# A change to a kernel

A Trainium2 kernel in Tile. Each change is traced through the code before it is run; then its result is given, and at the end why.

## The inputs

From the reference program:

~~~python
D_MODEL = 1024
BATCH = 1
SEQ = 1024
DEPTH = 1
DEC_BATCH = 8
DEC_SEQ = 4
PAST_LEN = 8192
PAGE_SIZE = 128
D_MIX = 2 * D_MODEL
POOL_WIDTH = D_MIX // 4
POOL_WINDOWS = (2, 4, 8, 16)
POOL_GROUPS = len(POOL_WINDOWS)
POOL_GDIM = POOL_WIDTH // POOL_GROUPS
POOL_BUF = max(POOL_WINDOWS) - 1
SSD_WIDTH = D_MIX // 2
SSD_HEAD_DIM = 64
SSD_HEADS = SSD_WIDTH // SSD_HEAD_DIM
SSD_GROUPS = 2
SSD_HPG = SSD_HEADS // SSD_GROUPS
SSD_STATE = 128
SSD_CHUNK = 128
SSD_GN = SSD_GROUPS * SSD_STATE
SSD_CONV_DIM = SSD_WIDTH + 2 * SSD_GN
CONV_WIDTH = 4
LRU_WIDTH = D_MIX // 4
LRU_HEADS = 8
LRU_HDIM = LRU_WIDTH // LRU_HEADS
LRU_C = 8.0
N_MEM = 256
MEM_HEADS = 4
MEM_HDIM = D_MODEL // MEM_HEADS
D_FF = -(-8 * D_MODEL // (3 * 256)) * 256
EPS = 1e-6
OFF_POOL = 0
OFF_Z = OFF_POOL + POOL_WIDTH
OFF_XBC = OFF_Z + SSD_WIDTH
OFF_DT = OFF_XBC + SSD_CONV_DIM
OFF_GATE = OFF_DT + SSD_HEADS
OFF_LRU = OFF_GATE + LRU_WIDTH
N_IN = OFF_LRU + LRU_WIDTH
F32 = jnp.float32
~~~

The reference program's inputs, by name, type and shape:

~~~text
x_prompt: float32 [1, 1024, 1024]
x_sample: float32 [8, 4, 1024]
mem_prompt: float32 [1, 256, 1024]
state_pool: float32 [1, 8, 15, 512]
state_ssd_conv: float32 [1, 8, 3, 1536]
state_ssd: float32 [1, 8, 16, 64, 128]
state_lru_conv: float32 [1, 8, 3, 512]
state_lru: float32 [1, 8, 512]
cache_mem_k: float32 [1, 8, 256, 4, 256]
cache_mem_v: float32 [1, 8, 256, 4, 256]
norm_mix: float32 [1, 1024]
w_in: float32 [1, 1024, 4112]
pool_w: float32 [1, 4, 128, 128]
pool_scale: float32 [1, 512]
ssd_conv_w: float32 [1, 4, 1536]
ssd_conv_b: float32 [1, 1536]
ssd_dt_bias: float32 [1, 16]
ssd_a_log: float32 [1, 16]
ssd_d: float32 [1, 16]
ssd_norm: float32 [1, 1024]
lru_conv_w: float32 [1, 4, 512]
lru_conv_b: float32 [1, 512]
lru_wa: float32 [1, 8, 64, 64]
lru_ba: float32 [1, 8, 64]
lru_wx: float32 [1, 8, 64, 64]
lru_bx: float32 [1, 8, 64]
lru_lambda: float32 [1, 512]
w_out: float32 [1, 2048, 1024]
norm_mem: float32 [1, 1024]
w_mem_q: float32 [1, 1024, 1024]
w_mem_k: float32 [1, 1024, 1024]
w_mem_v: float32 [1, 1024, 1024]
w_mem_o: float32 [1, 1024, 1024]
norm_ffn: float32 [1, 1024]
w_ffn_gate: float32 [1, 1024, 2816]
w_ffn_up: float32 [1, 1024, 2816]
w_ffn_down: float32 [1, 2816, 1024]
norm_final: float32 [1024]
~~~

## The kernel

This version passes the check below. Parts that the changes do not touch are left out, as marked.

~~~python
import heapq
import itertools
from contextlib import ExitStack
import concourse.bass as bass
import concourse.tile as tile
from concourse import mybir
from concourse._compat import with_exitstack
F32 = mybir.dt.float32
F32R = mybir.dt.float32r
AF = mybir.ActivationFunctionType
OP = mybir.AluOpType
PSUM = bass.MemoryType.PSUM
P = 128
SEQ, NB, NS = 1024, 8, 4
ST = NB * NS
T = SEQ + ST
CW = 352
NCH = 3
LASTP = SEQ - 2 * CW
DM = 1024
KD = DM // P
FF = 2816
FT = FF // P
FGROUPS = ((0, 6), (6, 6), (12, 6), (18, 4))
LAST = ((0, 384), (384, 768), (768, T))
POOL_WINDOWS = (2, 4, 8, 16)
# ... lines 27 to 32 stand in the diff
    out, at = {}, 0
    for k, w in widths.items():
        out[k] = (at, at + w)
        at += w
    return out, at
COFF, NCONST = _offsets()
MOFF = dict(tri=(0, 128), ident=(128, 256), tris=(256, 352), blk=(352, 448), bsel=(448, 456))
NMASK = 456
SOFF, _at = {}, 0
for _k, _w in dict(ppool=60, psconv=36, plconv=12, plru=4, spool=480, ssconv=288, slconv=96, slru=32).items():
    SOFF[_k] = (_at, _at + _w)
    _at += _w
NSMALL = _at
@with_exitstack
def hybrid_step(ctx, tc, xT, memT, consts_d, masks_d, wbd_d, poolw_d, spool_d, w_kv, w_xbc, w_dt, w_lg, w_pool, w_z, h0_d,
                w_out1, w_out2, w_q, kc_d, vc_d, w_o, w_gu, w_down,
                yT, ktT, vN, smallo, pssd, sssd):
    nc = tc.nc
    ctx.enter_context(tc.manual_schedule(engines={mybir.EngineType.PE, mybir.EngineType.SP}))
# ... lines 52 to 60 stand in the diff
    def slot(dt=F32, name="s"):
        return sl.tile([P, T], dt, tag="slot", name=nm(name))
    now, queue = [0], []
    def spawn(gen):
        step(gen)
    def step(gen):
        n = next(gen, None)
        if n is not None:
            heapq.heappush(queue, (now[0] + n, next(order), gen))
    def tick():
        now[0] += 1
        while queue and queue[0][0] <= now[0]:
            step(heapq.heappop(queue)[2])
    def drain():
        while queue:
            tick()
    order = itertools.count()
# ... lines 78 to 84 stand in the diff
        split_into(src, n, hi, lo, second)
        return hi, lo
    def split_into(src, n, hi, lo, second=nc.vector):
        for a in range(0, n, 512):
            b = min(a + 512, n)
            raw = wp.tile([P, b - a], F32, tag="wraw", name=nm("wraw"), bufs=3, padded_shape=[P, 512])
            nc.sync.dma_start(raw, src[:, a:b])
            nc.scalar.activation(hi[:, a:b], raw, AF.Copy)
            (second if a else nc.vector).tensor_tensor(lo[:, a:b], raw, hi[:, a:b].bitcast(F32), op=OP.subtract)
    def strips():
        lists = [(w_xbc[m], DM) for m in (8, 10, 0, 1, 2, 3, 9, 11, 4, 5, 6, 7)]
        lists += [(w_pool[g], DM) for g in range(4)]
        lists += [(w_lg[4 * j + t], DM) for t in range(4) for j in range(2)]
        lists += [(w_z[m], DM) for m in range(8)]
# ... lines 99 to 109 stand in the diff
            if w is not None:
                yield w
        yield ahead
    weights = strips()
    def unit(out, w, xs, cols, kk):
        whi, wlo = w
        for k in range(kk):
            a, b = k * P, k * P + P
            xh, xl = xs[k]
            nc.tensor.matmul(out, whi[:, a:b], xh[:, cols], start=k == 0, stop=False)
            nc.tensor.matmul(out, whi[:, a:b], xl[:, cols], start=False, stop=False)
            nc.tensor.matmul(out, wlo[:, a:b], xh[:, cols], start=False, stop=k == kk - 1)
            if k == kk // 2 - 1:
                tick()
        tick()
    def ch(c):
        return slice(c * CW, (c + 1) * CW)
    cst = cp.tile([P, NCONST], F32, name="cst")
    msk = cp.tile([P, NMASK], F32, name="msk")
    ones = cp.tile([P, P], F32, name="ones")
    nc.vector.memset(ones, 1.0)
    def cc(name, i=None, n=1):
        a, b = COFF[name]
        return cst[:, a:b] if i is None else cst[:, a + i:a + i + n]
# ... lines 134 to 136 left out
    ident = mk("ident")
    tri = mk("tri")
    tris = mk("tris")[:ST]
    sp = ctx.enter_context(tc.tile_pool(name="sp", bufs=2))
    def newton(r, v, q):
        nc.scalar.activation(q, v, AF.Sqrt)
        nc.vector.reciprocal(r, q)
        nc.vector.tensor_tensor(q, r, r, op=OP.mult)
        nc.vector.tensor_tensor(q, q, v, op=OP.mult)
        nc.vector.tensor_scalar(q, q, -0.5, 1.5, op0=OP.mult, op1=OP.add)
        nc.vector.tensor_tensor(r, r, q, op=OP.mult)
    ready = [True] * NCH
    def rstd(c, acc, rbc, n0=0, n1=2):
        ready[c] = False
        yield n0
        pv = smps(name="pv")
        w = (P, P, CW - 2 * P)
        for t in range(3):
            nc.tensor.matmul(pv[:w[t], t:t + 1], acc[:, t * P:t * P + w[t]], ones[:, :1], start=True, stop=True)
        v = sp.tile([P, 3], F32, tag="nv", name=nm("nv"))
        r = sp.tile([P, 3], F32, tag="nr", name=nm("nr"))
        q = sp.tile([P, 3], F32, tag="nq", name=nm("nq"))
        nc.gpsimd.memset(v, 1.0)
        nc.vector.tensor_scalar(v[:, :2], pv[:, :2], 1.0 / DM, EPS, op0=OP.mult, op1=OP.add)
        nc.vector.tensor_scalar(v[:w[2], 2:], pv[:w[2], 2:3], 1.0 / DM, EPS, op0=OP.mult, op1=OP.add)
        newton(r, v, q)
        yield n1
        pb = smps(name="pb")
        for t in range(3):
            nc.tensor.transpose(pb[:, t * P:t * P + w[t]], r[:w[t], t:t + 1].to_broadcast([w[t], P]), ident[:w[t], :w[t]])
        nc.scalar.activation(rbc[:, ch(c)], pb[:, :CW], AF.Copy)
        ready[c] = True
    def scaled(c, fn):
        while not ready[c]:
            yield 1
        fn()
    def square_into(acc, src, first, tmp, eng=nc.gpsimd):
        if first:
            nc.scalar.activation(acc, src, AF.Square)
        else:
            nc.scalar.activation(tmp, src, AF.Square)
            eng.tensor_tensor(acc, acc, tmp, op=OP.add)
    def upair(hi, lo, src, gname, m, cols):
        nc.scalar.activation(hi[:, cols], src, AF.Copy, scale=cc(gname, m))
        nc.vector.scalar_tensor_tensor(lo[:, cols], src, cc(gname, m), hi[:, cols].bitcast(F32), op0=OP.mult, op1=OP.subtract)
# ... lines 182 to 187 stand in the diff
    outs = sd.tile([P, NSMALL], F32, name="outs")
    def so(name):
        a, b = SOFF[name]
        return outs[:, a:b]
    def token_rstd(acc, r, v, q):
        pv = smps(name="pv")
        for t in range(9):
            n = min(P, T - t * P)
            nc.tensor.matmul(pv[:n, t:t + 1], acc[:, t * P:t * P + n], ones[:, :1], start=True, stop=True)
        nc.gpsimd.memset(v, 1.0)
        nc.vector.tensor_scalar(v[:, :8], pv[:, :8], 1.0 / DM, EPS, op0=OP.mult, op1=OP.add)
        nc.vector.tensor_scalar(v[:ST, 8:], pv[:ST, 8:9], 1.0 / DM, EPS, op0=OP.mult, op1=OP.add)
        newton(r, v, q)
    kv_order = ExitStack()
    kv_order.enter_context(tc.manual_schedule(engines={mybir.EngineType.Activation, mybir.EngineType.DVE}))
    mhi = [slot(F32R, "mhi")[:, :DM].rearrange("p (k m) -> p k m", k=4) for _ in range(2)]
    mlo = [slot(F32R, "mlo")[:, :DM].rearrange("p (k m) -> p k m", k=4) for _ in range(2)]
    mr = [slot(name="mraw")[:, :DM].rearrange("p (k m) -> p k m", k=4) for _ in range(2)]
    raws = [slot(name="kvw")[:, :DM] for _ in range(6)]
    kvw = {}
    def issue(i, a=0, b=DM):
        nc.sync.dma_start(raws[i % 6][:, a:b], w_kv[i][:, a:b])
    def split(i, part=(0, DM)):
        if part[0] == 0:
            kvw[i] = slot(F32R, "kvh")[:, :DM], slot(F32R, "kvl")[:, :DM]
        b = slice(*part)
        hi, lo = (t[:, b] for t in kvw[i])
        nc.scalar.activation(hi, raws[i % 6][:, b], AF.Copy)
        nc.vector.tensor_tensor(lo, raws[i % 6][:, b], hi.bitcast(F32), op=OP.subtract)
# ... lines 217 to 219 left out
    def split_mem(j, a, b):
        for k in range(a, b, 2):
            e = min(k + 2, b)
            nc.scalar.activation(mhi[j][:, k:e], mr[j][:, k:e], AF.Copy)
            nc.vector.tensor_tensor(mlo[j][:, k:e], mr[j][:, k:e], mhi[j][:, k:e].bitcast(F32), op=OP.subtract)
# ... lines 225 to 229 left out
    issue(0, 512, DM)
# ... lines 231 to 236 left out
    split(0, (512, DM))
    split_mem(1, 0, 4)
    mpairs = [(mhi[k // 4][:, k % 4, :], mlo[k // 4][:, k % 4, :]) for k in range(KD)]
# ... lines 240 to 242 left out
    rb0 = slot(name="rbc")
    acc = slot(name="acc")
    xs = []
    def rstd_all():
        yield 0
        t9 = tp.tile([P, 27], F32, tag="cy", name="t9", bufs=5, padded_shape=[P, CY])
        r, v, q = t9[:, :9], t9[:, 9:18], t9[:, 18:]
        token_rstd(acc, r, v, q)
        yield 1
        for a in range(0, 9, 4):
            pb = smps(name="pb")
            n = min(T - a * P, 512)
            for t in range(a, min(a + 4, 9)):
                w = min(P, T - t * P)
                nc.tensor.transpose(pb[:, (t - a) * P:(t - a) * P + w], r[:w, t:t + 1].to_broadcast([w, P]), ident[:w, :w])
            nc.scalar.activation(rb0[:, a * P:a * P + n], pb[:, :n], AF.Copy)
    def norm_x(c):
        if c == 0:
            u.extend((slot(F32R, "uh"), slot(F32R, "ul")) for _ in range(KD))
        for k in range(KD):
            x, (hi, lo) = xs[k][:, ch(c)], u[k]
            nc.vector.scalar_tensor_tensor(x, x, cc("gmix", k), rb0[:, ch(c)], op0=OP.mult, op1=OP.mult)
            nc.scalar.activation(hi[:, ch(c)], x, AF.Copy)
            (nc.gpsimd if k % 2 else nc.vector).tensor_tensor(lo[:, ch(c)], x, hi[:, ch(c)].bitcast(F32), op=OP.subtract)
    def beside(i):
        if 0 <= i - 1 < KD:
            x = slot(name="x")
            nc.sync.dma_start(x, xT[(i - 1) * P:(i - 1 + 1) * P, :])
            xs.append(x)
# ... lines 272 to 276 left out
        if 0 <= k < KD:
            square_into(acc, xs[k], k == 0, slot(name="sq") if k else None, nc.vector if k > 4 else nc.gpsimd)
        if k == KD - 1 + 2:
            spawn(rstd_all())
    for m in range(8):
        beside(m)
        pk = ps.tile([P, 256], F32, tag="mm", name=nm("pk"), bufs=3)
        unit(pk, kvw[m], mpairs, slice(0, 256), KD)
        kt = tp.tile([P, 256], F32, tag="cy", name=nm("kt"), bufs=5, padded_shape=[P, CY])
        nc.scalar.activation(kt, pk, AF.Copy)
        nc.scalar.dma_start(ktT[m * P:(m + 1) * P, :], kt)
    wdt = tp.tile([P, KD * 16], F32, tag="cy", name="wdt", bufs=5, padded_shape=[P, CY])
    wdt3 = wdt.rearrange("p (k n) -> p k n", k=KD)
    dpad = slot(F32R, name="dpad")[:, :DM]
    dpad3 = dpad.rearrange("p (k n) -> p k n", k=KD)
    nc.gpsimd.memset(dpad.bitcast(F32), 0.0)
    pv = [ps.tile([P, 512], F32, tag="mm", name=nm("pvv"), bufs=3) for _ in range(3)] + [smps(name="pvv")]
    for k in range(KD):
# ... lines 295 to 299 left out
        whi, wlo = kvw[8 + k]
        for i in range(2):
            for j in range(2):
                a, e = slice(i * P, (i + 1) * P), slice(j * 512, (j + 1) * 512)
                hi, lo = mpairs[k]
                nc.tensor.matmul(pv[2 * i + j], hi[:, a], whi[:, e], start=k == 0, stop=False)
                nc.tensor.matmul(pv[2 * i + j], lo[:, a], whi[:, e], start=False, stop=False)
                nc.tensor.matmul(pv[2 * i + j], hi[:, a], wlo[:, e], start=False, stop=k == KD - 1)
        tick()
    nc.scalar.activation(dpad3[:, :, :16], wdt3, AF.Copy)
    nc.vector.tensor_tensor(dpad3[:, :, 32:48], wdt3, dpad3[:, :, :16].bitcast(F32), op=OP.subtract)
    drain()
# ... lines 312 to 323 left out
    def softplus(p, x, n):
        tt = lambda tag: tp.tile([P, n], F32, tag=tag, name=nm("sp"), bufs=1, padded_shape=[P, CY])
# ... lines 326 to 356 left out
    def time_steps():
# ... lines 358 to 367 left out
        for n, t0, t1 in ((P, 0, 8), (96, 8, 9)):
# ... lines 369 to 406 left out
        at = tp.tile([P, P], F32, tag="cy", name="acsT", bufs=5, padded_shape=[P, CY])
# ... lines 408 to 421 left out
        nc.scalar.activation(y, psum, AF.Identity, scale=w[3], bias=w[4])
# ... lines 423 to 451 left out
    def ssd_prompt(g):
# ... lines 453 to 457 left out
        def load(c):
            segs = [sd.tile([P, 4, P], F32, tag="seg", name=nm("seg"), bufs=4) for _ in range(2)]
            for q in range(2):
                nc.sync.dma_start(segs[q], acs_dram[None, h0(c) + 4 * q:h0(c) + 4 * q + 4, :].to_broadcast([P, 4, P]))
            return segs
        def first(c, segs):
# ... lines 464 to 523 left out
    def ssd_sample(g):
# ... lines 525 to 527 left out
        cs = sd.tile([P, ST], F32, tag="cs", name=nm("cs"), bufs=1)
# ... lines 529 to 559 left out
        x3 = sd.tile([96, 512], F32R, tag="x3", name=nm("x3"), bufs=1)
# ... lines 561 to 584 left out
        def load_state(b):
            h0s.append(sd.tile([P, 512], F32, tag=tags[b % len(tags)], name=nm("h0"), bufs=1))
# ... lines 587 to 629 left out
        nc.scalar.activation(tr, pr, AF.Tanh, scale=0.5, bias=hb[:, t:t + 1])
        nc.scalar.activation(ti, pi, AF.Tanh, scale=0.5, bias=hb[:, 4 + t:5 + t])
        nc.scalar.activation(ac, tr, AF.Exp, scale=m4[:, t:t + 1], bias=m4[:, t:t + 1])
        nc.scalar.activation(th, tr, AF.Tanh, scale=m4[:, t:t + 1], bias=m4[:, t:t + 1])
# ... lines 634 to 640 left out
        nc.scalar.activation(s, s, AF.Sqrt, scale=-1.0)
# ... lines 642 to 676 left out
    H = 15
    def pool_unit(g, win, c, p, raws, pw):
# ... lines 679 to 693 left out
        s, L, d, i, lo = raw, H + n, 1, 0, 0
# ... lines 695 to 704 left out
        if c == 2:
            s, d, i, lo = rs, 1, 0, 0
# ... lines 707 to 716 left out
        nc.scalar.activation(ya, pp, AF.Copy, scale=cc("pscale", g))
        nc.scalar.dma_start(ya_dram[:, g, ch(c)], ya)
    def pool():
        for g, win in enumerate(POOL_WINDOWS):
# ... lines 721 to 723 left out
            raws = []
# ... lines 725 to 730 left out
    def z_proj(ms):
        for m in ms:
# ... lines 733 to 737 left out
            for c in range(NCH):
# ... lines 739 to 744 left out
                sq = tp.tile([P, CW], F32, tag="cy", name=nm("sq"), bufs=5, padded_shape=[P, CY]) if m else None
# ... lines 746 to 754 left out
    drain()
# ... lines 756 to 763 left out
    rp = ctx.enter_context(tc.tile_pool(name="rp", bufs=1))
    rbc = rp.tile([P, T], F32, tag="rbc", name="rbc_ssd")
    bp_ = ExitStack()
    bp = bp_.enter_context(tc.tile_pool(name="bp", bufs=1))
# ... lines 768 to 772 left out
    def reload():
        for i in range(8):
            t = bp.tile([P, T], F32, tag="yr", name=nm("yr"), bufs=2)
            nc.sync.dma_start(t, ya_dram[:, i, :])
            hi, lo = slot(F32R, "yh"), slot(F32R, "yl")
# ... lines 778 to 782 left out
    for m in range(8):
# ... lines 784 to 786 left out
        for c in range(NCH):
            p = mmps()
            unit(p, w, z_pairs, ch(c), 8)
            def evac(m=m, c=c, p=p):
                t = bp.tile([P, CW], F32, tag="ev", name=nm("ev"), bufs=3)
                nc.vector.tensor_tensor(t, p, rbc[:, ch(c)], op=OP.mult)
                nc.gpsimd.tensor_tensor(h[m][:, ch(c)], h[m][:, ch(c)], t, op=OP.add)
            spawn(scaled(c, evac))
    drain()
    u = [(slot(F32R, "uh"), slot(F32R, "ul")) for _ in range(8)]
    def residual(m, c, p, acc, first, gname, tmp, last=True):
        hc = h[m][:, ch(c)]
        nc.vector.tensor_tensor(hc, hc, p, op=OP.add)
        if last:
            square_into(acc, hc, first, tmp)
            if gname:
                upair(*u[m], hc, gname, m, ch(c))
    acc = rp.tile([P, T], F32, tag="acc", name="acc_mem", bufs=1)
    for m in range(8):
        w = next(weights)
        for c in range(NCH):
            p = mmps()
            unit(p, w, ypairs, ch(c), 8)
            tmp = bp.tile([P, CW], F32, tag="ev", name=nm("ev"), bufs=3)
# ... lines 811 to 813 left out
    s2 = ctx.enter_context(tc.tile_pool(name="s2", bufs=1))
    slot2 = lambda dt, name: s2.tile([P, T], dt, tag="slot2", name=nm(name), bufs=5)
    with ExitStack() as at:
# ... lines 817 to 826 left out
        def softmax(src, rows, out, t):
            mx = sp.tile([P, 1], F32, tag="mx", name=nm("mx"), bufs=4)
            sm = sp.tile([P, 1], F32, tag="smx", name=nm("smx"), bufs=4)
# ... lines 830 to 832 left out
            nc.vector.reciprocal(sm[:rows], sm[:rows])
            nc.vector.tensor_scalar(out, out, sm[:rows], None, op0=OP.mult)
        def halves(hi, lo, src, eng=nc.vector):
            nc.scalar.activation(hi, src, AF.Copy)
            eng.tensor_tensor(lo, src, hi.bitcast(F32), op=OP.subtract)
        def q_proj(ms):
            for m in ms:
                qq[m] = (slot(F32R, "qh"), slot(F32R, "ql"))
                w = next(weights)
                for c in range(NCH):
                    p = mmps()
                    unit(p, w, u, ch(c), KD)
                    halves(qq[m][0][:, ch(c)], qq[m][1][:, ch(c)], p)
        def raw_tile(src):
            t = ap.tile([P, 2, 256], F32, tag="kvraw", name=nm("kvraw"), bufs=3)
            nc.sync.dma_start(t, src)
            return t
        def cache_pairs():
            ahead = []
            for hd in range(4):
                for src in (kc_d, vc_d):
                    for b in range(NB):
                        hi = ap.tile([P, 2, 256], F32R, tag="kvhi", name=nm("kvhi"), bufs=3)
                        lo = ap.tile([P, 2, 256], F32R, tag="kvlo", name=nm("kvlo"), bufs=3)
                        halves(hi, lo, raw_tile(src[hd, b]), nc.gpsimd if b % 2 else nc.vector)
                        ahead.append((hi, lo))
                        if len(ahead) > 2:
                            yield ahead.pop(0)
            yield from ahead
        def memory_pair(src):
            t = slot2(F32R, "mem")[:, :DM].rearrange("p (s k m) -> p s k m", s=2, k=2)
            halves(t[:, 0], t[:, 1], raw_tile(src))
            return t
        diag = rp.tile([P, T], F32R, tag="rbc", name="diag")
        nc.gpsimd.memset(diag.bitcast(F32), 0.0)
        twice = ap.tile([2 * ST, ST], F32, name="twice")
        nc.gpsimd.tensor_copy(twice[:ST], ident[:ST, :ST])
        nc.gpsimd.tensor_copy(twice[ST:], ident[ST:2 * ST, ST:2 * ST])
        pace = [1]
        def cached(name, side):
# ... lines 873 to 875 left out
            yield pace[0]
            pr = smps((2 * ST, 256), name=name)
            for b in range(NB):
                pair = next(pairs)
                for k in range(2):
                    for z in range(2):
                        nc.tensor.matmul(pr, diag[:, k * 512 + b * 2 * ST:k * 512 + (b + 1) * 2 * ST], pair[z][:, k],
                                         start=b + k + z == 0, stop=b + k + z == NB + 1)
                if b % 2:
                    yield pace[0]
            out = ap.tile([2 * ST, 256], F32, tag="cout", name=nm("cout"), bufs=1)
            nc.scalar.activation(out, pr, AF.Copy)
            return out
        def sample_head(hd):
            def queries(k, hi, lo):
                for part, src in ((hi, qq[2 * hd + k][0]), (lo, qq[2 * hd + k][1])):
                    nc.scalar.activation(part, smp(src[:, SEQ:]).bitcast(F32), AF.Copy)
            s = yield from cached("psa", queries)
            yield pace[0]
            pss = smps((ST, 256), name="pst")
# ... lines 896 to 898 left out
            yield 2 * pace[0]
            ppt = smps((P, 2, ST), name="ppa")
            for i in range(2):
                nc.tensor.transpose(ppt[:, i], pr[:ST, i * P:(i + 1) * P], ident[:ST, :ST])
            os_ = yield from cached("poz", lambda k, hi, lo: halves(hi, lo, smp(ppt[:, k])))
            yield pace[0]
            pot = smps((P, 2, ST), name="pot")
            for j in range(2):
                nc.tensor.matmul(pot[:, j], os_[:, j * P:(j + 1) * P], twice, start=True, stop=True)
            for j in range(2):
                nc.scalar.activation(o[2 * hd + j][:, SEQ:], pot[:, j], AF.Copy)
        kps = []
        def load_keys():
            a = len(kps) * 256
            kps.append(memory_pair(ktT[a:a + 256, :].rearrange("(k p) m -> p k m", p=P)))
        def head(hd):
# ... lines 915 to 917 left out
            for m in (2 * hd, 2 * hd + 1):
                o[m] = slot2(F32, "o") if m in (4, 5) else slot(name="o")
            spawn(sample_head(hd))
            prs, pts = {}, {}
            for lt in range(13):
                if lt < 8:
                    cols = slice(lt * P, (lt + 1) * P)
                    pss = smps((P, 256), name="pss")
                    for k in range(2):
                        for a, b in ((0, 0), (0, 1), (1, 0)):
                            nc.tensor.matmul(pss, q[k][a][:, cols], kp[:, b, k], start=k + a + b == 0, stop=k + a == 2)
                    prs[lt] = ap.tile([P, 256], F32, tag="prob", name=nm("prob"), bufs=4)
                    softmax(pss, P, prs[lt], lt)
                if 2 <= lt < 10:
# ... lines 932 to 934 left out
                    ppt = smps((P, 256), name="ppt")
                    for j in range(2):
                        nc.tensor.transpose(ppt[:, j * P:(j + 1) * P], prs[i][:, j * P:(j + 1) * P], ident)
                    t = pts[i // 2][:, :, :, i % 2 * P:(i % 2 + 1) * P]
                    halves(t[:, 0], t[:, 1], ppt.rearrange("p (i l) -> p i l", i=2))
                if lt >= 5 and lt % 2 and lt < 12:
                    n = (lt - 5) // 2
                    poa = smps(name="poa")
                    for j in range(2):
                        for i in range(2):
                            for a, b in ((0, 0), (0, 1), (1, 0)):
                                nc.tensor.matmul(poa[:, j * 256:(j + 1) * 256], vp[:, a, i, j * P:(j + 1) * P], pts[n][:, b, i],
                                                 start=i + a + b == 0, stop=i + a == 2)
                    for j in range(2):
                        nc.scalar.activation(o[2 * hd + j][:, n * 256:(n + 1) * 256], poa[:, j * 256:(j + 1) * 256], AF.Copy)
                if lt == 8 and hd < 3:
                    load_keys()
                yield pace[0]
# ... lines 953 to 959 stand in the diff
                r.append((hi, lo))
            return r
        spawn(score_scale())
        pairs = cache_pairs()
        load_keys()
        q_proj((0, 1))
        for hd in range(3):
            spawn(head(hd))
            q_proj((2 * hd + 2, 2 * hd + 3))
        op0 = opairs(0)
        h = [slot2(F32, "h") if m < 1 else slot(name="h") for m in range(8)]
# ... lines 971 to 1038 stand in the diff
            yield n0
            n = b - a
            pv = smps(name="pv")
            v, r, q = (fp.tile([P, 4], F32, tag=t, name=nm(t), bufs=2) for t in ("fv", "fr", "fq"))
            nc.gpsimd.memset(v, 1.0)
            cuts = [(t, t * P, min(n, t * P + P)) for t in range(-(-n // P))]
            for t, i, j in cuts:
                nc.tensor.matmul(pv[:j - i, t:t + 1], acc[:, a + i:a + j], ones[:, :1], start=True, stop=False)
                nc.tensor.matmul(pv[:j - i, t:t + 1], sq[:, i:j], ones[:, :1], start=False, stop=True)
            k = n // P
            nc.vector.tensor_scalar(v[:, :k], pv[:, :k], 1.0 / DM, EPS, op0=OP.mult, op1=OP.add)
            if n % P:
                nc.vector.tensor_scalar(v[:n % P, k:k + 1], pv[:n % P, k:k + 1], 1.0 / DM, EPS, op0=OP.mult, op1=OP.add)
            newton(r, v, q)
            yield n1
            pb = smps(name="pb")
            for t, i, j in cuts:
                nc.tensor.transpose(pb[:, i:j], r[:j - i, t:t + 1].to_broadcast([j - i, P]), ident[:j - i, :j - i])
            nc.scalar.activation(rbc[:, a:b], pb[:, :n], AF.Copy)
            for m in (0, 3, 1, 2, 6, 4, 5, 7):
                hc = h[m][:, a:b]
                (nc.gpsimd if m % 3 == 0 else nc.vector).tensor_tensor(hc, hc, rbc[:, a:b], op=OP.mult)
                (nc.sync if m % 3 else nc.scalar).dma_start(yT[m * P:(m + 1) * P, a:b], hc)
        for a, b in LAST:
            for m in range(8):
                p = ps.tile([P, b - a], F32, tag="mm", name=nm("mm"), bufs=3)
                unit(p, ws[m], hid, slice(a, b), nf)
                hc = h[m][:, a:b]
                nc.vector.tensor_tensor(hc, hc, p, op=OP.add)
                sq = fp.tile([P, b - a], F32, tag="sq", name=nm("sq"), bufs=3, padded_shape=[P, 384])
                if m:
                    nc.scalar.activation(sq, hc, AF.Square)
                    if m < 7:
                        nc.gpsimd.tensor_tensor(acc[:, a:b], acc[:, a:b], sq, op=OP.add)
                else:
                    nc.scalar.activation(acc[:, a:b], hc, AF.Square)
# ... lines 1075 to 1080 stand in the diff
    c = np.ascontiguousarray
    def strips(w, kk=None):
        k, m = w.shape
        return c(w.reshape(k // P, P, m // P, P).transpose(2, 1, 0, 3).reshape(m // P, P, k))
    def feat(v):
        f = v.shape[-1]
        v = v.reshape(-1, f // P, P)
        return c(v.transpose(2, 1, 0)).reshape(P, -1)
    def rows(v):
        return np.broadcast_to(v.reshape(1, -1), (P, v.size))
    w_in = i["w_in"][0]
    off = np.cumsum([0, 512, 1024, 1536, 16, 512, 512])
    part = [w_in[:, a:b] for a, b in zip(off[:-1], off[1:])]
    a = {}
    a["xT"] = c(np.concatenate([i["x_prompt"][0].T, i["x_sample"].reshape(ST, DM).T], axis=1))
    a["memT"] = c(i["mem_prompt"][0].T)
    conv = np.concatenate([np.concatenate([i["ssd_conv_w"][0], i["ssd_conv_b"]]), np.concatenate([i["lru_conv_w"][0], i["lru_conv_b"]])], axis=1)
    icnt = np.stack([1.0 / np.minimum(np.arange(16) + 1, w) for w in POOL_WINDOWS]).astype(np.float32)
    pieces = dict(conv=feat(conv), pscale=feat(i["pool_scale"]), gmix=feat(i["norm_mix"]), gmem=feat(i["norm_mem"]),
                  gffn=feat(i["norm_ffn"]), gfin=feat(i["norm_final"]), gssd=feat(i["ssd_norm"]),
# ... lines 1101 to 1115 left out
    for j, n in enumerate(("lru_wa", "lru_wx")):
# ... lines 1117 to 1122 left out
    a["w_kv"] = np.concatenate([strips(i["w_mem_k"][0]), i["w_mem_v"][0].reshape(KD, P, DM)])
    a["w_xbc"] = strips(part[2])
    a["w_dt"] = c(part[3].reshape(KD, P, 16).transpose(1, 0, 2).reshape(P, KD * 16))
# ... lines 1126 to 1128 left out
    a["h0_d"] = c(i["state_ssd"][0].transpose(0, 3, 1, 2).reshape(NB, P, DM))
# ... lines 1130 to 1137 left out
    a["w_o"] = np.stack([strips(i["w_mem_o"][0][:512]), strips(i["w_mem_o"][0][512:])])
    a["w_gu"] = np.stack([strips(i["w_ffn_gate"][0]), strips(i["w_ffn_up"][0])])
    a["w_down"] = strips(i["w_ffn_down"][0])
    return a
def _unlayout(o):
    import numpy as np
    c = np.ascontiguousarray
    y = o["yT"]
    s = o["smallo"]
    def back(name, *lead):
        a, b = SOFF[name]
        n = int(np.prod(lead))
        return c(s[:, a:b].reshape(P, -1, n).transpose(2, 1, 0).reshape(1, *lead, -1))
    return (c(y[:, :SEQ].T)[None], c(y[:, SEQ:].T).reshape(NB, NS, DM),
            back("ppool", 1, 15), back("psconv", 1, 3), c(o["pssd"].T).reshape(1, 1, 16, 64, P),
            back("plconv", 1, 3), back("plru", 1),
            c(o["ktT"].T).reshape(1, 1, 256, 4, 256), o["vN"].reshape(1, 1, 256, 4, 256),
            back("spool", NB, 15), back("ssconv", NB, 3), c(o["sssd"].transpose(0, 2, 1)).reshape(1, NB, 16, 64, P),
            back("slconv", NB, 3), back("slru", NB))
def kernel(**inputs):
    import numpy as np
# ... lines 1159 to 1165 stand in the diff
        hybrid_step(tc, **args)
    r = run_bass_kernel_spmd(nc, [arrays], core_ids=[0])
    return _unlayout(r.results[0])
~~~

## The check

Each version is built for the chip and then run in the instruction-level simulator with its race detector on. The run must end, and the outputs must be finite and agree with the reference within bounds. A version can fail by a data race, a semaphore race, a deadlock, NaN or inf, wrong values, a read of memory that it has not written, or a refusal by the build. The simulator fills memory that was never written with NaN and refuses most reads of bytes that still belong to an earlier tile. Tile gives a tile its slot at its first write; tiles of one tag take their slots in the order in which the code first writes them, while other ready work may be reordered; a deadlock over slots is found when the kernel is built.

## Change 1, to the kernel above

~~~diff
--- before.py
+++ after.py
@@ -27,6 +27,8 @@
 EPS = 1e-6
 NCK = SEQ // P
 CY = 15 + CW
+TH = T // 2
+HB = TH // 2
 def _offsets():
     widths = dict(conv=16 * 5, pscale=4, gmix=8, gmem=8, gffn=8, gfin=8, gssd=8, dskip=8, alog=16, dtb=16,
                   lba=4, lbx=4, lam=4, lh0=32, sconv=288, lconv=96, icnt=64)
@@ -52,9 +54,11 @@
     cp = ctx.enter_context(tc.tile_pool(name="cp", bufs=1))
     wp = ctx.enter_context(tc.tile_pool(name="wp", bufs=2))
     sl = ctx.enter_context(tc.tile_pool(name="sl", bufs=28))
-    ps = ctx.enter_context(tc.tile_pool(name="ps", bufs=4, space=PSUM))
+    ps_ = ExitStack()
+    ps = ps_.enter_context(tc.tile_pool(name="ps", bufs=4, space=PSUM))
     dr = ctx.enter_context(tc.tile_pool(name="dr", bufs=1, space=bass.MemoryType.DRAM))
     cnt = [0]
+    sm_bufs = 5
     def nm(s):
         cnt[0] += 1
         return f"{s}{cnt[0]}"
@@ -78,7 +82,7 @@
     def mmps():
         return ps.tile([P, CW], F32, tag="mm", name=nm("mm"), bufs=3)
     def smps(shape=(P, 512), name="sm"):
-        return ps.tile(list(shape), F32, tag="sm", name=nm(name), bufs=5)
+        return ps.tile(list(shape), F32, tag="sm", name=nm(name), bufs=sm_bufs)
     def load_split(src, n, second):
         hi = wp.tile([P, n], F32R, tag="whi", name=nm("whi"), bufs=2, padded_shape=[P, 1024])
         lo = wp.tile([P, n], F32R, tag="wlo", name=nm("wlo"), bufs=2, padded_shape=[P, 1024])
@@ -99,11 +103,9 @@
         mixers = len(lists)
         lists += [(w_out2[m], DM) for m in range(8)] + [(w_out1[m], DM) for m in range(8)]
         lists += [(w_q[m], DM) for m in range(8)]
-        lists += [(w_o[g, m], 512) for g in range(2) for m in range(8)]
-        for f0, nf in FGROUPS:
-            lists += [(w_gu[j, f], DM) for f in range(f0, f0 + nf) for j in range(2)]
-            if f0 + nf < FT:
-                lists += [(w_down[m, :, f0 * P:(f0 + nf) * P], nf * P) for m in range(8)]
+        lists += [(w_o[0, m], 512) for m in range(8)]
+        yield from one_ahead(lists, mixers)
+    def one_ahead(lists, mixers=0):
         ahead = None
         for i, (s, n) in enumerate(lists):
             w, ahead = ahead, load_split(s, n, nc.gpsimd if i < mixers else nc.vector)
@@ -182,6 +184,7 @@
     ya_dram = dr.tile([P, 8, T], F32, name="ya_dram")
     acs_dram = dr.tile([P, P], F32, name="acs_dram")
     h_dram = dr.tile([P, 8, T], F32, name="h_dram")
+    hid_dram = dr.tile([P, FT, T], F32, name="hid_dram")
     mx_ = ExitStack()
     tp = mx_.enter_context(tc.tile_pool(name="tp", bufs=2))
     sd = mx_.enter_context(tc.tile_pool(name="sd", bufs=1))
@@ -953,7 +956,7 @@
         def opairs(g):
             r = []
             for m in range(4 * g, 4 * g + 4):
-                hi, lo = slot(F32R, "oh"), slot(F32R, "ol")
+                hi, lo = slot(F32R, "oh"), slot2(F32R, "ol") if m == 4 else slot(F32R, "ol")
                 for c in range(NCH):
                     nc.scalar.activation(hi[:, ch(c)], o[m][:, ch(c)], AF.Copy)
                     nc.vector.tensor_tensor(lo[:, ch(c)], o[m][:, ch(c)], hi[:, ch(c)].bitcast(F32), op=OP.subtract)
@@ -971,68 +974,277 @@
         nc.sync.dma_start(h[0], h_dram[:, 0, :])
         pace[0] = 2
         spawn(head(3))
-        def w_o_half(g, op):
+        def w_o_first(op):
             for m in range(8):
                 w = next(weights)
-                if g == 0 and m < 7:
+                if m < 7:
                     nc.sync.dma_start(h[m + 1], h_dram[:, m + 1, :])
                 for c in range(NCH):
                     p = mmps()
                     unit(p, w, op, ch(c), 4)
-                    if g:
-                        tmp = ap.tile([P, CW], F32, tag="ev", name=nm("ev"), bufs=2)
-                        residual(m, c, p, acc[:, ch(c)], m == 0, "gffn", tmp)
-                        if m == 7:
-                            spawn(rstd(c, acc[:, ch(c)], rbc, 5, 2))
-                    else:
-                        residual(m, c, p, None, False, None, None, last=False)
-        w_o_half(0, op0)
+                    residual(m, c, p, None, False, None, None, last=False)
+        w_o_first(op0)
         drain()
         op1 = opairs(1)
         rbc = rp.tile([P, T], F32, tag="rbc", name="rbc_ffn")
-        u = [(slot(F32R, "uh"), slot2(F32R, "ul") if m < 4 else slot(F32R, "ul")) for m in range(8)]
-        w_o_half(1, op1)
-    with tc.tile_pool(name="fp", bufs=1) as fp:
-        def hidden(f0, nf):
-            hid = []
-            for f in range(f0, f0 + nf):
-                wg = next(weights)
-                wu = next(weights)
-                hh = slot(F32R, "hh")
-                hl = slot(F32R, "hl") if f - f0 < 3 else fp.tile([P, T], F32R, tag="hl", name=nm("hl"), bufs=3)
-                for c in range(NCH):
-                    pg, pu = mmps(), mmps()
-                    unit(pg, wg, u, ch(c), KD)
-                    unit(pu, wu, u, ch(c), KD)
-                    def evac(c=c, pg=pg, pu=pu, hh=hh, hl=hl):
-                        t1 = fp.tile([P, CW], F32, tag="t1", name=nm("t1"), bufs=2)
-                        t2 = fp.tile([P, CW], F32, tag="t2", name=nm("t2"), bufs=2)
-                        nc.vector.tensor_tensor(t1, pg, rbc[:, ch(c)], op=OP.mult)
-                        nc.scalar.activation(t1, t1, AF.Silu)
-                        nc.vector.tensor_tensor(t2, pu, rbc[:, ch(c)], op=OP.mult)
-                        nc.vector.tensor_tensor(t2, t2, t1, op=OP.mult)
-                        nc.scalar.activation(hh[:, ch(c)], t2, AF.Copy)
-                        nc.vector.tensor_tensor(hl[:, ch(c)], t2, hh[:, ch(c)].bitcast(F32), op=OP.subtract)
-                    spawn(scaled(c, evac))
-                hid.append((hh, hl))
-            return hid
+    fp_ = ExitStack()
+    fp = fp_.enter_context(tc.tile_pool(name="fp", bufs=1, reuse_waits="tile"))
+    def both(t, c):
+        return t.rearrange("p (s t) -> p s t", s=2)[:, :, c * HB:(c + 1) * HB]
+    def rstd2(c):
+        pv = smps(name="pv")
+        cuts = [(2 * s + i, s * TH + c * HB + i * P, P) for s in range(2) for i in range(2)]
+        cuts += [(4 + s, s * TH + c * HB + 2 * P, HB - 2 * P) for s in range(2)]
+        for i, a, n in cuts:
+            nc.tensor.matmul(pv[:n, i:i + 1], acc[:, a:a + n], ones[:, :1], start=True, stop=True)
+        v, r, q = (sp.tile([P, 6], F32, tag=t, name=nm(t)) for t in ("nv", "nr", "nq"))
+        nc.gpsimd.memset(v, 1.0)
+        nc.vector.tensor_scalar(v[:, :4], pv[:, :4], 1.0 / DM, EPS, op0=OP.mult, op1=OP.add)
+        nc.vector.tensor_scalar(v[:HB - 2 * P, 4:], pv[:HB - 2 * P, 4:6], 1.0 / DM, EPS, op0=OP.mult, op1=OP.add)
+        newton(r, v, q)
+        yield 2
+        for s in range(2):
+            pb = smps(name="pb")
+            a0 = s * TH + c * HB
+            for i, a, n in cuts:
+                if a0 <= a < a0 + HB:
+                    nc.tensor.transpose(pb[:, a - a0:a - a0 + n], r[:n, i:i + 1].to_broadcast([n, P]), ident[:n, :n])
+            nc.scalar.activation(rbc[:, a0:a0 + HB], pb[:, :HB], AF.Copy)
+    X = {}
+    def quarters(t, q):
+        return t[:, q * HB:(q + 1) * HB]
+    def sides(c, n0):
+        yield n0
+        yield from rstd2(c)
+        un = {}
+        def normed(k):
+            un[k] = fp.tile([P, 4, HB], F32, tag="ar", name=nm("un"), bufs=4)
+            for j in range(2):
+                nc.scalar.activation(un[k][:, 2 * j:2 * j + 2], both(h[k + 4 * j], c), AF.Copy, scale=cc("gffn", k + 4 * j))
+                (nc.gpsimd if j else nc.vector).tensor_tensor(un[k][:, 2 * j:2 * j + 2], un[k][:, 2 * j:2 * j + 2], both(rbc, c),
+                                                              op=OP.mult)
+        def pair(t, q, n, src):
+            hi = t[:, q * HB:(q + n) * HB].rearrange("p (s t) -> p s t", s=n)
+            lo = t[:, (q + n) * HB:(q + 2 * n) * HB].rearrange("p (s t) -> p s t", s=n)
+            nc.scalar.activation(hi, src, AF.Copy)
+            nc.vector.tensor_tensor(lo, src, hi.bitcast(F32), op=OP.subtract)
+            return [(quarters(t, q + i), quarters(t, q + n + i)) for i in range(n)]
+        normed(0)
+        for k in range(4):
+            if k < 3:
+                normed(k + 1)
+            u4 = un[k]
+            tt = fp.tile([P, 4, HB], F32, tag="as", name=nm("tt"), bufs=2)
+            if k % 2 == 0:
+                first = slot(F32R, "x1")
+            X["B11", k, c] = pair(first, k % 2 * 2, 1, u4[:, 0:1])[0]
+            nc.vector.tensor_tensor(tt[:, 0:2], u4[:, 1::2], u4[:, 0:2], op=OP.subtract)
+            nc.vector.tensor_tensor(tt[:, 2], u4[:, 3], tt[:, 0], op=OP.subtract)
+            nc.vector.tensor_tensor(tt[:, 3], u4[:, 2], tt[:, 2], op=OP.subtract)
+            X["T2", k, c], X["T4", k, c] = pair(slot(F32R, "x2"), 0, 2, tt[:, 2:4])
+            X["B21", k, c], X["B22", k, c] = pair(slot(F32R, "x3"), 0, 2, u4[:, 2:4])
+            X["T1", k, c], X["T3", k, c] = pair(slot(F32R, "x4"), 0, 2, tt[:, 0:2])
+    held = []
+    def hold():
+        m = len(held)
+        if m % 2 == 0:
+            hold.at = [(wp if m < 4 else fp).tile([P, DM], F32R, tag=t if m < 4 else "b" + t, name=nm(t), bufs=2) for t in ("whi", "wlo")]
+        hi, lo = (t[:, m % 2 * 512:m % 2 * 512 + 512] for t in hold.at)
+        split_into(w_o[1, m], 512, hi, lo)
+        held.append((hi, lo))
+    hold()
+    for c in range(2):
+        for m in range(8):
+            while len(held) < min(m + 2, 8):
+                hold()
+            for s in range(2):
+                cols = slice(s * TH + c * HB, s * TH + (c + 1) * HB)
+                p = mmps()[:, :HB]
+                unit(p, held[m], op1, cols, 4)
+                nc.vector.tensor_tensor(h[m][:, cols], h[m][:, cols], p, op=OP.add)
+            if m:
+                sq = fp.tile([P, 2, HB], F32, tag="sq2", name=nm("sq"), bufs=2)
+                nc.scalar.activation(sq, both(h[m], c), AF.Square)
+                nc.gpsimd.tensor_tensor(both(acc, c), both(acc, c), sq, op=OP.add)
+            else:
+                nc.scalar.activation(both(acc, c), both(h[m], c), AF.Square)
+            if c:
+                nc.scalar.dma_start(h_dram[:, m, :], h[m])
+        if c == 0:
+            spawn(sides(0, 4))
+    drain()
+    ps_.close()
+    sm_bufs = 2
+    ps_ = ExitStack()
+    ps = ps_.enter_context(tc.tile_pool(name="ps2", bufs=2, space=PSUM, reuse_waits="tile"))
+    spawn(sides(1, 1))
+    def lefts(pairs):
+        raws = []
+        def load(i):
+            r = [fp.tile([P, DM], F32, tag="ar", name=nm("ar"), bufs=4, padded_shape=[P, T]) for _ in range(2)]
+            for k in range(2):
+                for t, src in zip(r, pairs[i]):
+                    nc.sync.dma_start(t[:, k * 512:k * 512 + 512], src[:, k * 512:k * 512 + 512])
+            raws.append(r)
+        load(0)
+        for i in range(len(pairs)):
+            (a11, a12), (a21, a22) = [(t[:, :512], t[:, 512:]) for t in raws.pop(0)]
+            if i + 1 < len(pairs):
+                load(i + 1)
+            sa, sb = (fp.tile([P, DM], F32, tag="as", name=nm("as"), bufs=2, padded_shape=[P, T]) for _ in range(2))
+            s1, s2, s3, s4 = sa[:, :512], sa[:, 512:], sb[:, :512], sb[:, 512:]
+            nc.gpsimd.tensor_tensor(s1, a21, a22, op=OP.add)
+            nc.gpsimd.tensor_tensor(s3, a11, a21, op=OP.subtract)
+            nc.vector.tensor_tensor(s2, s1, a11, op=OP.subtract)
+            nc.vector.tensor_tensor(s4, a12, s2, op=OP.subtract)
+            for n, srcs in enumerate(((a11, s2), (a12, s3), (s1, a22), (s4,))):
+                pool, b = (fp, "b") if n % 2 else (wp, "")
+                hi, lo = (pool.tile([P, DM], F32R, tag=b + t, name=nm(t), bufs=2) for t in ("whi", "wlo"))
+                for j, src in enumerate(srcs):
+                    a = slice(j * 512, j * 512 + 512)
+                    nc.scalar.activation(hi[:, a], src, AF.Copy)
+                    nc.vector.tensor_tensor(lo[:, a], src, hi[:, a].bitcast(F32), op=OP.subtract)
+                yield [(hi[:, j * 512:j * 512 + 512], lo[:, j * 512:j * 512 + 512]) for j in range(len(srcs))]
+    lead = [0]
+    def ahead_of(gen):
+        got = []
+        for x in gen:
+            got.append(x)
+            while len(got) > lead[0]:
+                yield from got.pop(0)
+        for x in got:
+            yield from x
+    PRODUCTS = ("B11", 0, True), ("T2", 1, True), ("B21", 0, False), ("T3", 1, False), ("T1", 2, True), ("T4", 3, True), ("B22", 2, False)
+    NF2 = FT // 2
+    blocks = ahead_of(lefts([(w_gu[j, 2 * f], w_gu[j, 2 * f + 1]) for f in range(NF2) for j in range(2)]))
+    def product(i, w, G, c, kk):
+        xb, g, begins = PRODUCTS[i]
+        whi, wlo = w
+        for k in range(kk):
+            a, b = k * P, k * P + P
+            xh, xl = X[xb, k, c]
+            out = G[g][:, c, :HB]
+            nc.tensor.matmul(out, whi[:, a:b], xh, start=begins and k == 0, stop=False, skip_group_check=True)
+            nc.tensor.matmul(out, whi[:, a:b], xl, start=False, stop=False, skip_group_check=True)
+            nc.tensor.matmul(out, wlo[:, a:b], xh, start=False, stop=k == kk - 1, skip_group_check=True)
+        tick()
+    def strassen(kk, after, by_part):
+        G = {}
+        if by_part:
+            ws = [next(blocks) for _ in range(7)]
+            for c in range(2):
+                for i in range(7):
+                    g = PRODUCTS[i][1]
+                    if g not in G:
+                        G[g] = ps.tile([P, 2, 512], F32, tag="st", name=nm("st"), bufs=3)
+                    product(i, ws[i], G, c, kk)
+                    after(i, slice(c, c + 1), G)
+                G = {}
+            return
+        for i in range(7):
+            g = PRODUCTS[i][1]
+            if g not in G:
+                G[g] = ps.tile([P, 2, 512], F32, tag="st", name=nm("st"), bufs=3)
+            w = next(blocks)
+            for c in range(2):
+                product(i, w, G, c, kk)
+            after(i, slice(0, 2), G)
+    def temps():
+        t = slot2(F32, "tm")
+        return [t[:, i * TH:(i + 1) * TH].rearrange("p (c t) -> p c t", c=2) for i in range(2)]
+    add, sub, mul = OP.add, OP.subtract, OP.mult
+    for f in range(NF2):
+        s22, s12 = temps()
+        s21, s11 = temps()
+        ga = [s11, s12, s21, s22]
+        def gate(i, cs, G):
+            m1, u2, u3 = s22[:, cs], s12[:, cs], s21[:, cs]
+            at = lambda g: G[g][:, cs, :HB]
+            vec = nc.vector.tensor_tensor
+            if i == 0:
+                nc.scalar.activation(m1, at(0), AF.Copy)
+            elif i == 1:
+                vec(u2, m1, at(1), op=add)
+            elif i == 2:
+                nc.scalar.activation(s11[:, cs], at(0), AF.Silu)
+            elif i == 3:
+                vec(u3, m1, at(1), op=add)
+            elif i == 4:
+                vec(m1, u3, at(2), op=add)
+                nc.scalar.activation(m1, m1, AF.Silu)
+            elif i == 5:
+                vec(u3, u3, at(3), op=add)
+                nc.scalar.activation(u3, u3, AF.Silu)
+            else:
+                vec(u2, u2, at(2), op=add)
+                nc.scalar.activation(u2, u2, AF.Silu)
+        strassen(4, gate, f == 0)
+        lead[0] = 2
+        v22, v12 = temps()
+        v21, _ = temps()
+        def up(i, cs, G):
+            m1, u2, u3 = v22[:, cs], v12[:, cs], v21[:, cs]
+            at = lambda g: G[g][:, cs, :HB]
+            vec = nc.vector.tensor_tensor
+            if i == 0:
+                nc.scalar.activation(m1, at(0), AF.Copy)
+            elif i == 1:
+                vec(u2, m1, at(1), op=add)
+            elif i == 2:
+                vec(s11[:, cs], s11[:, cs], at(0), op=mul)
+            elif i == 3:
+                vec(u3, m1, at(1), op=add)
+            elif i == 4:
+                vec(m1, u3, at(2), op=add)
+                nc.gpsimd.tensor_tensor(s22[:, cs], s22[:, cs], m1, op=mul)
+            elif i == 5:
+                vec(u3, u3, at(3), op=add)
+                nc.gpsimd.tensor_tensor(s21[:, cs], s21[:, cs], u3, op=mul)
+            else:
+                vec(u2, u2, at(2), op=add)
+                vec(s12[:, cs], s12[:, cs], u2, op=mul)
+        strassen(4, up, f == NF2 - 1)
+        for n, t in enumerate(ga):
+            nc.scalar.dma_start(hid_dram[:, 2 * f + n // 2, n % 2 * TH:(n % 2 + 1) * TH], t.rearrange("p c t -> p (c t)"))
+    drain()
+    fp_.close()
+    ps_.close()
+    sm_bufs = 5
+    ps_ = ExitStack()
+    ps = ps_.enter_context(tc.tile_pool(name="ps3", bufs=4, space=PSUM, reuse_waits="tile"))
+    with tc.tile_pool(name="fq", bufs=1, reuse_waits="tile") as fp:
+        hids = []
+        def load_hidden():
+            f = len(hids)
+            hi, lo = slot(F32R, "hh"), slot(F32R, "hl")
+            nc.sync.dma_start(lo.bitcast(F32), hid_dram[:, f, :])
+            nc.scalar.activation(hi, lo.bitcast(F32), AF.Copy)
+            nc.vector.tensor_tensor(lo, lo.bitcast(F32), hi.bitcast(F32), op=OP.subtract)
+            hids.append((hi, lo))
+        weights = one_ahead([(w_down[m, :, f0 * P:(f0 + nf) * P], nf * P) for f0, nf in FGROUPS[:-1] for m in range(8)])
+        for _ in range(FGROUPS[0][1]):
+            load_hidden()
+        h = [slot2(F32, "h") if m < 5 else slot(name="h") for m in range(8)]
+        nc.sync.dma_start(h[0], h_dram[:, 0, :])
         for f0, nf in FGROUPS[:-1]:
-            hid = hidden(f0, nf)
             for m in range(8):
                 w = next(weights)
+                if f0 == 0 and m < 7:
+                    nc.sync.dma_start(h[m + 1], h_dram[:, m + 1, :])
+                if len(hids) < min(f0 + nf + 6, FT):
+                    load_hidden()
                 for c in range(NCH):
                     p = mmps()
-                    unit(p, w, hid, ch(c), nf)
+                    unit(p, w, hids[f0:f0 + nf], ch(c), nf)
                     nc.vector.tensor_tensor(h[m][:, ch(c)], h[m][:, ch(c)], p, op=OP.add)
         f0, nf = FGROUPS[-1]
+        hid = hids[f0:]
         ws = []
         def last_strip():
             t = slot(F32R, "wd")
             m = len(ws)
             split_into(w_down[m, :, f0 * P:(f0 + nf) * P], nf * P, t[:, :nf * P], t[:, nf * P:2 * nf * P])
             ws.append((t[:, :nf * P], t[:, nf * P:2 * nf * P]))
-        last_strip()
-        hid = hidden(f0, nf)
         while len(ws) < 8:
             last_strip()
         def finish(a, b, sq, n0, n1):
@@ -1075,6 +1287,7 @@
                 nc.scalar.activation(hc, hc, AF.Copy, scale=cc("gfin", m))
             spawn(finish(a, b, sq, *((3, 3) if b < T else (0, 0))))
         drain()
+    ps_.close()
 _OUTS = dict(yT=(DM, T), ktT=(DM, 256), vN=(256, DM), smallo=(P, NSMALL), pssd=(P, DM), sssd=(NB, P, DM))
 def _layout(i):
     import numpy as np
@@ -1159,7 +1372,7 @@
     import concourse.bacc as bacc
     from concourse.bass_utils import run_bass_kernel_spmd
     arrays = _layout({k: np.asarray(v) for k, v in inputs.items()})
-    nc = bacc.Bacc("TRN2", target_bir_lowering=False, num_devices=1)
+    nc = bacc.Bacc("TRN2", target_bir_lowering=False, num_devices=1, dynamic_dma_scratch_size=1024)
     args = {k: nc.dram_tensor(k, a.shape, mybir.dt.from_np(a.dtype), kind="ExternalInput").ap() for k, a in arrays.items()}
     args |= {k: nc.dram_tensor(k, s, F32, kind="ExternalOutput").ap() for k, s in _OUTS.items()}
     with tile.TileContext(nc) as tc:
~~~

### Trace

1. The hunks, in order.
 - Constants: `TH` = 528, `HB` = 264.
 - `ps` moves to its own `ExitStack`; `sm_bufs` parametrises tag `sm`.
 - `strips` ends at `w_o[0]`; `one_ahead` is split out.
 - `hid_dram` [128, 22, 1056] is new in DRAM.
 - `opairs`: the low half for m == 4 goes to `slot2`.
 - The second `w_o` half, `rstd2` and `sides` fill `X` from 28 `slot` tiles; pool `fp` has tags `ar`, `as`, `bwhi`, `bwlo`, `sq2`.
 - Pool `ps2` (`st`, `sm`) carries seven-product gate and up matmuls, with output through `hid_dram`.
 - Pools `ps3` and `fq` carry the down projection, with `h` reloaded.
 - `dynamic_dma_scratch_size=1024`.

2. PSUM. `ps` holds 3 `mm` + 5 `sm` = 8 banks. `ps2` has `[P, 2, 512]` F32 in 3 buffers, two banks each, so 6, plus `sm_bufs = 2`: 8. `ps3` is 3 + 5 = 8 again. `mmps` and `smps` read `ps` and `sm_bufs` from the enclosing function, so rebinding reaches them. `drain()` stands before both closes, so no generator keeps an old tile. Each matmul output is `G[g][:, c, :HB]`, 264 words at the start of one bank. Closed.

3. SBUF bytes per partition during `fp`.
 - `wp`: 4 × 4096 + 3 × 2048 = 22528.
 - `sl`: 28 × 4224 = 118272.
 - `s2`: 5 × 4224 = 21120.
 - `rp`: 2 × 4224 = 8448.
 - `cp`: 2624 + 1824 + 512 = 4960.
 - `sp`: about 450.
 - `fp`: `ar` 16896, `as` 8448, `bwhi` and `bwlo` 16384, `sq2` 4224, together 45952.
 
 The sum is about 221730. The Trainium skill's SBUF page gives 224 KiB, 229376 bytes, less the descriptor scratch. With 16 KiB of scratch, about 208 KiB would be too little; with 1024 it is about 223 KiB, leaving about 6600. This assumes `bp` closed in the left-out lines before `s2`, and nothing large in lines 134 to 136. Every DMA printed comes from `nc.sync` or `nc.scalar`, and that skill's DMA page puts the descriptor carveout only on the GpSimd path. It fits on the printed lines.

4. `slot` occupancy in the second `w_o` half. `op1` holds 4 highs and 3 lows, and `h[1..7]` holds 7, so 14. `sides(0)` takes `x1` twice and `x2`, `x3`, `x4` four times each: 14. The total is exactly 28. Could `sides(1)` starve? It runs after the last `w_o` unit, so the 7 of `op1` are free: k=0 takes 4 and k=1 takes 3. By k=2, `normed(0..3)` has been emitted, so `h[4]`, `h[1]`, `h[5]`, `h[2]`, `h[6]`, `h[3]` and `h[7]` need only those reads and their store. Seven more suffice. In `slot2` at `opairs(1)` there are `h[0]`, `o[4]`, `o[5]` and the new low: 4 of 5 once `drain()` has retired head 3.

5. Tag `ar`: could it deadlock? At f=0 the seven `next(blocks)` calls write r0 (2 tiles) and r1 (2). r1 is read only by item 1, in code after the c=1 products, which need `X[.., 1]`, which need four `un` tiles. `normed(0)` and `normed(1)` take r0's slots, whose readers all precede. At k=1, `normed(2)` comes after every k=0 read of `un[0]`, so that slot is free; `normed(3)` takes that of `un[1]`. Slots come from a free pool, so r1 staying put blocks nothing. `as`: `sa` and `sb` have their last readers in item 0's four groups, emitted before `tt`. No cycle.

6. Weight tiles. Item 0 yields groups of 2, 2, 2, 1 blocks: groups 0 and 2 in `wp`, 1 and 3 in `fp`, two pairs each. `held` used the same tags (m<4 `wp`, the rest `fp`, two strips per tile), and its last readers are earlier units. With `lead[0] = 2` the generator writes g2 before yielding g0, and g4 only after g1's blocks are consumed; g0's products are emitted by then. The last `up` takes 7 blocks at once: four groups, eight tiles, which fits.

7. Timing of `X`. `spawn(sides(1, 1))` queues one tick ahead. Product 0 of f=0, c=0 ticks and `rstd2(1)` starts; two ticks later, at the end of product 2, all c=1 entries are emitted. c=1 begins at the eighth product, so `X[xb, k, 1]` exists. For c=0, `spawn(sides(0, 4))` has 16 units with two ticks each, then `drain()`.

8. `rstd2` indices. For c=0, cuts are columns 0..3 at 0, 128, 528, 656 with n=128, and 4, 5 at 256 and 784 with n=8. `v` is preset to 1.0, and `[:8, 4:]` reads `pv[:8, 4:6]`, both written. Each transpose lands at `a - a0` = 0, 128, 256, covering 264 columns; `rbc` gets both halves of part c.

9. The algebra. `u4` holds B11, B12, B21, B22. `u4[:, 1::2] - u4[:, 0:2]` gives T1 = B12−B11 and T3 = B22−B12; T2 = B22−T1; T4 = B21−T2. The left sums are S1 = A21+A22, S2 = S1−A11, S3 = A11−A21, S4 = A12−S2. The yield order a11, s2, a12, s3, s1, a22, s4 matches B11, T2, B21, T3, T1, T4, B22.
 - Group 0 ends as A11·B11 + A12·B21 = C11.
 - `u2` = P1+S2T2, and `u3` = P1 + group 1 after T3.
 - `m1` = u3+S1T1 = C22.
 - `u3` + A22·T4 = C21: expanding, the S2T2 + S3T3 − A22T2 parts cancel as in Winograd's form.
 - `u2` + group 2 (S1T1+S4B22) = C12.
 
 The stores map `ga` n to strip 2f + n//2 and token half n%2. Correct.

10. Accumulation across a read. Group 0 is read by `nc.scalar.activation(m1, at(0), AF.Copy)` and then product 2 adds with `start=False`. The Trainium skill's PSUM page says ScalarE reads leave the written bits alone and allows a synchronised read mid-group. c=0 and c=1 are different banks, and no other `start=True` lands in either while the tile lives. Group 3 reuses group 0's slot, whose last reader is at i == 2, before i == 5. Tile orders the engines on a bank.

11. Operand legality. The new GpSimd operations take `s22`, `s21`, `v22`, `v21`, `un`, `rbc`, `acc`, `sq`, `v`, `s1`, `s3` and raw weights, all SBUF; none takes PSUM. Every VectorE instruction has at most one PSUM input. All tiles start at partition 0.

12. `slot2` in the gate loop: two `s` tiles and two `v` tiles, beside `h[0]` until `sides(1)` has read it, so 5. At f=1 the new `s` tiles wait at most for `h[0]`'s last read and store and for the f=0 `v` tiles or stores, all emitted earlier. `up` multiplies `s11`, written at i == 2 of the gate. The unused half of the fourth temporary is never read.

13. Down projection. Six `load_hidden` calls take 12 slots; group 0 loads up to 12 strips, so 24, plus `h[5..7]` makes 27. At f0=6 the loads reuse group 0's slots, whose matmuls precede. At f0=12, `min(24, 22)` gives four more. `h[0]` is loaded before m=0 and `h[m + 1]` one step ahead, from `h_dram` stored at c=1 after the final add. `ws` takes 8 slots once group 2 is done: 8 + 8 + 3 = 19. `load_hidden` writes `lo` by DMA, then `hi`, then `lo` in place, in dependency order through the tiles.

14. Weighing. The riskiest new access is the `un` rotation beside r1 in `ar`; it closes on k=0's reads of `u4` preceding `normed(2)`. The exact 28 slots close on `slot2(F32R, "ol") if m == 4`. What remains is unseen: small constant tiles against some 6.6 KB, and the out-of-order close of the PSUM pool. No printed line leads to a fault, so the version is expected to pass.

Verdict before the run: it passes the check (chance of passing: 80 in 100).

### Result

The version passed the check. It also gave the right result on a Trainium2 chip.

## Why change 1 passed

A near version deadlocked:

~~~text
DeadlockException: Deadlock detected!
Tile whi1972_11752 (needed by I-11754, InstActivation from kernel.py::1105) is waiting for a slot of tag 'whi' of pool 'wp' (bufs=2); all of that tag's slots are held by whi1960_11718, whi1964_11730.
Tile whi1974_11758 (needed by I-11760, InstActivation from kernel.py::1105) is waiting for a slot of tag 'bwhi' of pool 'fp' (bufs=2); all of that tag's slots are held by whi1962_11724, whi1966_11736.
Tile un1984_11833 (needed by I-11834, InstActivation from kernel.py::1023) is waiting for a slot of tag 'ar' of pool 'fp' (bufs=4); all of that tag's slots are held by ar1956_11706, ar1957_11707, ar1968_11740, ar1969_11741.
[cut]
~~~

From that version to this one:

~~~diff
--- before.py
+++ after.py
@@ -1106,9 +1106,10 @@
                     nc.vector.tensor_tensor(lo[:, a], src, hi[:, a].bitcast(F32), op=OP.subtract)
                 yield [(hi[:, j * 512:j * 512 + 512], lo[:, j * 512:j * 512 + 512]) for j in range(len(srcs))]
-    def ahead_of(gen, n):
+    lead = [0]
+    def ahead_of(gen):
         got = []
         for x in gen:
             got.append(x)
-            if len(got) > n:
+            while len(got) > lead[0]:
                 yield from got.pop(0)
         for x in got:
@@ -1116,5 +1117,5 @@
     PRODUCTS = ("B11", 0, True), ("T2", 1, True), ("B21", 0, False), ("T3", 1, False), ("T1", 2, True), ("T4", 3, True), ("B22", 2, False)
     NF2 = FT // 2
-    blocks = ahead_of(lefts([(w_gu[j, 2 * f], w_gu[j, 2 * f + 1]) for f in range(NF2) for j in range(2)]), 2)
+    blocks = ahead_of(lefts([(w_gu[j, 2 * f], w_gu[j, 2 * f + 1]) for f in range(NF2) for j in range(2)]))
     def product(i, w, G, c, kk):
         xb, g, begins = PRODUCTS[i]
@@ -1179,4 +1180,5 @@
                 nc.scalar.activation(u2, u2, AF.Silu)
         strassen(4, gate, f == 0)
+        lead[0] = 2
         v22, v12 = temps()
         v21, _ = temps()
~~~

The weak place is the first gate pass. In `strassen` with `by_part` true, `ws = [next(blocks) for _ in range(7)]` pulls every block before any product is emitted. Those seven come from one item's groups g0 to g3, which fill both `whi` and both `bwhi` slots. The second-part products that free them need `X[.., 1]`, hence `un` tiles in tag `ar`.

`lead = [0]` with `while len(got) > lead[0]` yields each group at once, so the seventh block needs only g3. The generator pauses in item 0 with the second item's raw pair loaded and two `ar` slots free for `un`; `lead[0] = 2` comes only after that gate.

The near version used a fixed lead of 2 from the start. Yielding g3 required g4 and g5. The message shows `whi1972_11752` waiting behind two `whi` tiles, `whi1974_11758` behind two `bwhi` tiles, and `un1984_11833` behind four `ar` tiles. By the name counter those four are likely the second and third items' raw pairs. The second pair waits for readers in g4 and g5, and those wait for products that wait for `un`: a cycle.

The deciding rule comes from the code and the message: a slot is freed only after its tile's last access, here its last reader.

The trace in hindsight. The forecast was right. Step 5 decided it: its count of two raw pairs and two free `ar` slots holds, though it never names `lead = [0]`, on which it depends.

Step 6 is false: "With `lead[0] = 2` the generator writes g2 before yielding g0". At g0 the value is 0, so g0 is yielded first. A lead of 2 there is the near version's deadlock.

Step 9 is false: "the S2T2 + S3T3 − A22T2 parts cancel". They sum to (A21−A11)·B11, which turns A11·B11 into A21·B11; C21 is still right.

Step 3 rested on the scratch parameter's meaning and left-out lines, step 14 on the PSUM pool's close order; the result settles both for this build.

To carry over. When a change adds a look-ahead generator over slot-limited tiles, count the groups and raw tiles written before the first consumer is emitted, especially where one call pulls many blocks at once. Check that any setup still sharing those tags can get its slots.
